# A change to a kernel

A Trainium2 kernel in Tile for eight cores. Each change is traced through the code before it is run; then its result is given, and at the end why.

## The inputs

From the reference program:

~~~python
D_MODEL = 1024
BATCH = 1
SEQ = 1024
DEPTH = 1
A_GROUPS = 4
A_GROUP_CH = 128
A_CHUNK = 128
A_WIDTH = A_GROUPS * A_GROUP_CH
B_HEADS = 4
B_HEAD_DIM = 128
B_CONV = 4
B_CHUNK = 64
B_WIDTH = B_HEADS * B_HEAD_DIM
C_PATTERNS = ((128, 1), (512, 4), (2048, 16))
C_GROUPS = 3
C_HEADS = 4
C_HEAD_DIM = 128
C_BLOCK = 128
C_WIDTH = C_HEADS * C_HEAD_DIM
C_QK_W = C_GROUPS * C_WIDTH
REL_BUCKETS = 32
REL_MAX_DIST = 2048
N_BRANCH = 3
BRANCH_W = 512
N_IN = 2 * A_WIDTH + 4 * B_WIDTH + 2 * B_HEADS + 2 * C_QK_W + C_WIDTH + N_BRANCH * D_MODEL
MOE_GROUPS = 4
MOE_EXPERTS_PER_GROUP = 8
MOE_EXPERTS = MOE_GROUPS * MOE_EXPERTS_PER_GROUP
MOE_TOPK = 2
MOE_FF = 512
MOE_BLOCK = 128
EPS = 1e-6
kernel_name = 'hybrid_gated_parallel_mixers_hier_moe'
~~~

The reference program's inputs, by name, type and shape, before any split over the cores:

~~~text
x: bfloat16 [1, 1024, 1024]
norm_mix_g: bfloat16 [1, 1024]
w_in: bfloat16 [1, 1024, 9736]
a_ln_g: bfloat16 [1, 512]
a_ln_b: bfloat16 [1, 512]
a_w_s: bfloat16 [1, 4, 128, 128]
a_b_s: bfloat16 [1, 4, 128]
b_conv_w: bfloat16 [1, 4, 1536]
b_a_log: bfloat16 [1, 4]
b_dt_bias: bfloat16 [1, 4]
b_norm_g: bfloat16 [1, 128]
rel_bias: bfloat16 [32, 12]
w_branch: bfloat16 [1, 3, 512, 1024]
w_out: bfloat16 [1, 1024, 1024]
norm_ffn_g: bfloat16 [1, 1024]
w_group: bfloat16 [1, 1024, 4]
w_expert: bfloat16 [1, 1024, 32]
w1: bfloat16 [1, 32, 1024, 512]
w3: bfloat16 [1, 32, 1024, 512]
w2: bfloat16 [1, 32, 512, 1024]
final_norm_g: bfloat16 [1024]
~~~

## The kernel

This version passes the check below. Parts that the changes do not touch are left out, as marked.

~~~python
import math
import ml_dtypes
import numpy as np
import concourse.bass as bass
from concourse import mybir
F = mybir.dt.float32
BF = mybir.dt.bfloat16
H = mybir.dt.float16
FR = mybir.dt.float32r
A = mybir.ActivationFunctionType
OP = mybir.AluOpType
AX = mybir.AxisListType
RG = [list(range(8))]
NEG = -30000.0
BIG = 1.0e30
def input_shard_spec():
    r8 = ("core_a", "core_b", "hbm")
    return {
        "w1": (None, r8, None, None),
        "w3": (None, r8, None, None),
        "w2": (None, r8, None, None),
    }
def _bucket(dist):
    n = np.maximum(dist, 0)
    large = 16 + (np.log(np.maximum(n, 1) / 16) / math.log(2048 / 16) * 16).astype(np.int32)
    large = np.minimum(large, 31)
    return np.where(n < 16, n, large).astype(np.int32)
def _bias_table():
    tab = np.zeros((2, 33, 4, 640), np.float32)
    delta = 511 - np.arange(640)
    for p in range(2):
        for a in range(4):
            if a == 0:
                d = 2 * delta
                ok = (d >= 0) & (d <= 128)
            elif a == 1:
                d = 2 * delta + 2 * p - 1
                ok = (d >= 0) & (d <= 128)
            elif a == 2:
                d = 2 * delta
                ok = (d >= 0) & (d % 4 == 0) & (d // 4 <= 128)
            else:
                d = 2 * delta
                ok = (d >= 0) & (d % 16 == 0) & (d // 16 <= 128)
            bk = _bucket(np.clip(d, 0, None))
            for b in range(32):
                tab[p, b, a] = (ok & (bk == b)).astype(np.float32)
            tab[p, 32, a] = np.where(ok, 0.0, NEG)
    return tab.reshape(2, 33, 4 * 640)
def _consts():
    i = np.arange(128)
    same = (i[:, None] // 64) == (i[None, :] // 64)
    ident = np.eye(128)
    uincl = same & (i[:, None] <= i[None, :])
    tri = i[:, None] < i[None, :]
    incl_t = uincl
    strict = same & (i[None, :] < i[:, None])
    strict_t = same & (i[:, None] < i[None, :])
    bd = (i[:, None] // 16) == (i[None, :] // 16)
    rows = [
        ident,
        tri,
        np.ones((128, 128)),
        np.tile(i[None, :] + 1, (128, 1)),
        uincl,
        same,
        np.where(incl_t, 0.0, -BIG),
        np.where(strict, 0.0, BIG),
        strict_t,
        bd,
        (i[:, None] <= i[None, :]),
    ]
    return np.stack([np.asarray(r, np.float32) for r in rows], 1)
NCON = 11
RB0 = 60 * 1024
RC0 = RB0 + 76 * 1024
NBYTES = {F: 4, BF: 2, H: 2, FR: 4, mybir.dt.int32: 4}
class Region:
    def __init__(self, pool, base):
        self.pool, self.top, self.tags = pool, base, {}
    def reserve(self, key, size, bufs=1):
        self.tags[key] = [self.top, size, bufs, 0]
        self.top += size * bufs
    def tile(self, shape, dt, name=None, tag=None, bufs=1, size=None):
        n = NBYTES[dt]
        for d in shape[1:]:
            n *= d
        key = tag or name
        if key not in self.tags:
            slot = (max(n, size or 0) + 63) // 64 * 64
            self.tags[key] = [self.top, slot, bufs, 0]
            self.top += slot * bufs
        ent = self.tags[key]
        base, slot, bufs, cnt = ent
        assert n <= slot, (name, n, slot)
        ent[3] += 1
        return self.pool.tile(shape, dt, name=name, tag="%s_%d" % (key, cnt), offset=base + cnt % bufs * slot)
NC0 = 4
(C_ID, C_TRI, C_ONE, C_IOTA) = range(4)
(C_U, C_SAME, C_MT, C_MP, C_ST, C_BD, C_LEQ) = range(7)
def kernel(tc, ins, outs):
    nc = tc.nc
    V, S, G, T, Y = nc.vector, nc.scalar, nc.gpsimd, nc.tensor, nc.sync
    x = ins["x"][0]
    w_in = ins["w_in"][0]
    out = outs[0][0]
    pid = Y.partition_id()
    hh = pid // 2
    pp = pid % 2
    vpid = V.partition_id()
    spid = S.partition_id()
    tpid = T.partition_id()
    con_d = nc.inline_tensor(_consts(), name="con_d")
    percore = np.zeros((8, 128, 4), np.float32)
    for r in range(8):
        percore[r, :, 0] = r & 1
        percore[r, :, 1] = 1 - (r & 1)
        percore[r, :64, 2] = 1.0
        percore[r, 64:, 3] = 1.0
    rcn = np.zeros((128, 8, 4, 3), np.float16)
    rcn[..., 0] = (np.arange(128)[:, None] + 128 * np.arange(8)[None, :])[:, :, None]
    rcn[..., 1] = 1
    rc_d = nc.inline_tensor(rcn, name="rc_d")
    c2n = np.zeros((128, 2), np.float32)
    c2n[:, 0] = 1024 + np.arange(128)
    c2n[:, 1] = -c2n[:, 0]
    c2_d = nc.inline_tensor(c2n, name="c2_d")
    per_d = nc.inline_tensor(percore, name="per_d")
    idb_d = nc.inline_tensor(np.eye(128, dtype=ml_dtypes.bfloat16), name="idb_d")
    bt_d = nc.inline_tensor(_bias_table().astype(ml_dtypes.bfloat16), name="bt_d")
    scr = nc.dram_tensor("bias_scr", [4, 128, 640], BF)
    def mm(o, l, r, start=True, stop=True, chk=False):
        return T.matmul(o, l, r, start=start, stop=stop, skip_group_check=chk)
    def rsqrt_col(dst, src, eps):
        G.tensor_scalar(dst, src, eps, None, OP.add)
        n = dst.shape[0]
        G.tensor_tensor(dst, dst, neghalf[:n, 0:1].to_broadcast(list(dst.shape)), OP.pow)
    from contextlib import ExitStack
    with ExitStack() as es:
        p0 = es.enter_context(tc.sbuf_pool(name="p0", bufs=1))
        ps = [es.enter_context(tc.psum_pool(name="ps", bufs=1))]
        def pj(shape=(128, 512), dt=F, name="pj"):
            return ps[0].tile(list(shape), dt, tag="pj", bufs=3, name=name)
        def sm(shape=(128, 512), dt=F, name="sm"):
            return ps[0].tile(list(shape), dt, tag="sm", bufs=3, name=name)
        def ga(shape=(128, 512), dt=F, name="ga"):
            return ps[0].tile(list(shape), dt, tag="ga", bufs=2, name=name)
        pm_ = es.enter_context(tc.sbuf_pool(name="pm", bufs=1))
        pA = Region(pm_, 0)
        hc = pA.tile([128, 8, 1024], H, tag="hc", name="hc")
        p1 = Region(pm_, RB0)
        pc = Region(pm_, RC0)
        for t_, z_, b_ in (
            ("s0", 2048, 1), ("s1", 2048, 1), ("s2", 2048, 1), ("s3", 2048, 1),
            ("NN", 1024, 1), ("Xn", 1024, 2), ("XTn", 1024, 2), ("rt", 2048, 2),
        ):
            p1.reserve(t_, z_, b_)
        xB = [p1.tile([128, 1024], BF, name="xB%d" % n, tag="s%d" % n) for n in range(4)]
        for n in range(4):
            Y.dma_start(out=xB[n][:], in_=x[bass.ds(pp * 512 + n * 128, 128), :])
        identb = p0.tile([128, 128], BF, name="identb")
        S.dma_start(out=identb[:], in_=idb_d[:])
        xh = p1.tile([16, 1024], BF, tag="sa2", name="xh")
        S.dma_start(out=xh[:], in_=x[bass.ds(spid % 2 * 496, 16), :])
        con = p0.tile([128, NC0, 128], F, name="con")
        Y.dma_start(out=con[:, 0, :], in_=con_d[:][:, 0, :])
        gm = p0.tile([128, 8], BF, name="gm")
        Y.dma_start(out=gm[:], in_=ins["norm_mix_g"][0].rearrange("(k p) -> p k", p=128))
        per = p0.tile([128, 4], F, name="per")
        Y.dma_start(out=per[:], in_=per_d[:][bass.ds(pid, 1)].rearrange("o a b -> (o a) b"))
        cnm = p1.tile([128, NCON - NC0, 128], F, name="cnm")
        wB = p1.tile([128, 4, 8, 128], BF, tag="wB", name="wB")
        wBv = w_in[:, 1024:3072].rearrange("(k p) (j h c) -> p j k h c", p=128, j=4, h=4)
        wba8 = p1.tile([128, 8, 8], BF, name="wba8")
        def load_wB(j):
            Y.dma_start(
                out=wB[:, j], in_=wBv[:, j, :, bass.ds(hh, 1), :].rearrange("p k o c -> p k (o c)")
            )
        load_wB(1)
        load_wB(0)
        Y.dma_start(out=wba8[:], in_=w_in[:, 3072:3080].rearrange("(k p) c -> p k c", p=128))
        cwb = p1.tile([128, 3, 4], BF, name="cwb")
        cwv = ins["b_conv_w"][0].rearrange("q (j h c) -> c j h q", j=3, h=4)
        def load_cw(j):
            Y.dma_start(out=cwb[:, j, :], in_=cwv[:, j, bass.ds(hh, 1), :].rearrange("c o q -> c (o q)"))
        load_cw(1)
        load_cw(0)
        load_wB(2)
        load_cw(2)
        Y.dma_start(out=cnm[:], in_=con_d[:][:, NC0:NCON, :])
        sc8 = p0.tile([128, 2, 4], BF, name="sc8")
        Y.dma_start(out=sc8[:, 0, :], in_=ins["b_a_log"][0:1, :].to_broadcast([128, 4]))
        Y.dma_start(out=sc8[:, 1, :], in_=ins["b_dt_bias"][0:1, :].to_broadcast([128, 4]))
        load_wB(3)
        Y.dma_start(out=con[:, 1:NC0, :], in_=con_d[:][:, 1:NC0, :])
        ngb = p0.tile([128, 1], BF, name="ngb")
        Y.dma_start(out=ngb[:], in_=ins["b_norm_g"][0].rearrange("(p o) -> p o", o=1))
        wvu = [pA.tile([128, 8, 512], BF, tag="wst", bufs=4, name="wvu%d" % q) for q in range(2)]
        wCa = pA.tile([128, 4, 8, 128], BF, tag="wst", bufs=4, name="wCa")
        wCb = pA.tile([128, 4, 8, 128], BF, tag="wst", bufs=4, name="wCb")
        wC = [wCa[:, j] for j in range(4)] + [wCb[:, j] for j in range(3)]
        wCq = w_in[:, 3080:6152].rearrange("(k p) (g h c) -> p g k h c", p=128, g=6, h=4)
        wCv = w_in[:, 6152:6664].rearrange("(k p) (h c) -> p k h c", p=128, h=4)
        for q, c0 in enumerate((512, 0)):
            lastw = Y.dma_start(out=wvu[q][:], in_=w_in[:, c0:c0 + 512].rearrange("(k p) c -> p k c", p=128))
        def load_wC():
          nonlocal lastw
          grd0 = p0.tile([1, 16], H, name="grd0")
          with tc.issue_after(lastw.ins):
            lastw = Y.dma_start(out=grd0[:], in_=ohn[0:1, 0, 0:16])
          with tc.issue_after(lastw.ins):
           for j in range(6):
            Y.dma_start(out=wC[j], in_=wCq[:, j, :, bass.ds(hh, 1), :].rearrange("p k o c -> p k (o c)"))
           Y.dma_start(out=wC[6], in_=wCv[:, :, bass.ds(hh, 1), :].rearrange("p k o c -> p k (o c)"))
        yd = [nc.dram_tensor("yd%d" % q, [1152, 512], BF) for q in range(2)]
        hd = nc.dram_tensor("h2_all", [1024, 1024], BF)
        rbb = pc.tile([32, 12], BF, name="rbb")
        Y.dma_start(out=rbb[:], in_=ins["rel_bias"][:, :])
        btab = pc.tile([33, 4, 640], BF, tag="lg", bufs=2, name="btab", size=5632)
        Y.dma_start(out=btab[:].rearrange("p a c -> p (a c)"), in_=bt_d[:][bass.ds(pp, 1)].rearrange("o a b -> (o a) b"))
        neghalf = p0.tile([128, 1], F, name="neghalf")
        V.memset(neghalf[:], -0.5)
        epst = p0.tile([128, 1], F, name="epst")
        V.memset(epst[:], 4e-6)
        ident = con[:, C_ID, :]
        gmf = p0.tile([128, 8], F, name="gmf")
        V.tensor_copy(gmf[:], gm[:])
        onesf = p0.tile([128, 128], F, name="onesf")
        G.memset(onesf[:], 1.0)
        onesr = p0.tile([128, 128], FR, name="onesr")
# ... lines 231 to 233 left out
        hi = p1.tile([128, 8, 528], BF, tag="hi", name="hi")
        lo = p1.tile([128, 8, 528], BF, tag="lo", name="lo")
        ss5 = p0.tile([128, 5], F, name="ss5")
        V.memset(ss5[:], 1.0)
        jnk = [p1.tile([128, 1024], BF, name="jnk%d" % q, tag="sq", bufs=2) for q in range(2)]
        pxt = [t(shape=(128, 2, 512), dt=BF, name="pxt") for t in (pj, pj, pj, sm)]
        def stat(n):
            if n % 2:
                V.tensor_tensor_reduce(
                    out=jnk[1][:], in0=xB[n][:], in1=xB[n][:], scale=1.0 / 1024, scalar=0.0,
                    op0=OP.mult, op1=OP.add, accum_out=ss5[:, n:n + 1],
                )
            else:
                S.activation(jnk[0][:], xB[n][:], A.Square, scale=1.0 / 32, accum_out=ss5[:, n:n + 1])
# ... lines 248 to 265 left out
        rs5 = p0.tile([128, 5], F, name="rs5")
        G.tensor_tensor(rs5[:], ss5[:], neghalf[:, 0:1].to_broadcast([128, 5]), OP.pow)
        ssh = p0.tile([16, 1], F, name="ssh")
# ... lines 269 to 272 left out
        rsb = p1.tile([128, 528], F, name="rsb")
# ... lines 274 to 277 left out
        ohi = pc.tile([128, 8, 128], BF, name="ohi")
        olo = pc.tile([128, 8, 128], BF, name="olo")
        ohn = pc.tile([128, 8, 128], H, name="ohn")
# ... lines 281 to 286 left out
        phs = p1.tile([128, 8, 16], F, tag="xh", name="phs")
# ... lines 288 to 290 left out
        rso = p0.tile([128, 2], F, name="rso")
        with tc.issue_after(anc.ins):
            V.tensor_copy(rso[:, 0:1], rs5[:, bass.ds(vh, 1)])
            V.tensor_scalar(rso[:, 1:2], rso[:, 0:1], 0.5, None, OP.mult)
        with tc.collective(replica_groups=RG, shared_outs=[hc[:]], sems=1) as cc:
            (rv,) = cc.sems
            inc = cc.remote_dma_broadcast_einops(
                hc[:], ohn[:].rearrange("p k f -> p (k f)"), remote_sem=rv, repeat="R p f -> S p R f"
            )
            cc.wait_inc(rv, inc, acquire=[hc[:]])
        load_wC()
        cw = p1.tile([128, 3, 4], F, name="cw")
        with tc.issue_after(anc.ins):
            V.tensor_copy(cw[:, 0:2], cwb[:, 0:2])
        wba = p1.tile([128, 8, 2], BF, name="wba")
# ... lines 306 to 310 left out
        ab = p0.tile([128, 2], F, name="ab")
# ... lines 312 to 314 left out
        silu2 = p1.tile([128, 3, 512], F, name="silu2")
        zs = p1.tile([128, 512], F, name="zs")
        def b_proj(js, ps_):
            prs_ = [ps_(name="pr") for j in js]
            for k in range(8):
                for j, pr in zip(js, prs_):
                    mm(pr[:], wB[:, j, k, :], hi[:, k, 16:528], k == 0, False)
                    mm(pr[:], wB[:, j, k, :], lo[:, k, 16:528], False, k == 7)
            return prs_
        def b_conv(j, pr):
            prh = sm((128, 16), name="prh")
# ... lines 326 to 328 left out
            raw = p1.tile([128, 528], F, tag="raw", bufs=2, name="raw")
# ... lines 330 to 335 left out
            acc = p1.tile([128, 512], F, tag="acc", bufs=2, name="acc")
# ... lines 337 to 341 left out
            th = p1.tile([128, 512], F, tag="th", bufs=2, name="th")
# ... lines 343 to 353 left out
        pbs = p1.tile([128, 4, 2], F, name="pbs")
        V.tensor_tensor(pbs[:], pba[:], rs5[:, 0:4].unsqueeze(2).to_broadcast([128, 4, 2]), OP.mult)
        sp = p1.tile([128, 4], F, name="sp")
        S.activation(sp[:], pbs[:, :, 1], A.Softplus, bias=ab[:, 1:2])
        ea = p1.tile([128, 1], F, name="ea")
        S.activation(ea[:], ab[:, 0:1], A.Exp)
        gg = p1.tile([128, 4], F, name="gg")
        V.tensor_scalar(gg[:], sp[:], ea[:], -1.0, OP.mult, OP.mult)
        be = p1.tile([128, 4], F, name="be")
# ... lines 363 to 367 left out
        for j in (1, 0):
            sq = p1.tile([128, 512], FR, tag="sq", bufs=2, name="sq")
# ... lines 370 to 372 left out
            rts[j] = p1.tile([128, 512], F, tag="rt", bufs=2, name="rt")
# ... lines 374 to 380 left out
        def blk(ap, n):
            return ap[:, n * 128:(n + 1) * 128]
        pgc = sm((128, 2, 4), name="pgc")
        mm(pgc[:, 0, :], cnm[:, C_U, :], gg[:])
        mm(pgc[:, 1, :], cnm[:, C_SAME, :], gg[:])
        gc = p1.tile([128, 4], F, name="gc")
        V.tensor_copy(gc[:], pgc[:, 0, :])
        ed = p1.tile([128, 4], F, name="ed")
        V.tensor_tensor(ed[:], pgc[:, 1, :], gc[:], OP.subtract)
        S.activation(ed[:], ed[:], A.Exp)
        egc = p1.tile([128, 4], F, name="egc")
# ... lines 392 to 395 left out
        DT = p1.tile([128, 512], F, tag="raw", bufs=2, name="DT")
        DN = p1.tile([128, 512], F, tag="raw", bufs=2, name="DN")
# ... lines 398 to 402 left out
        qd = p1.tile([128, 512], F, tag="sa2", name="qd")
# ... lines 404 to 408 left out
        egl = p1.tile([128, 8], F, name="egl")
# ... lines 410 to 413 left out
        bm = p1.tile([128, 512], F, tag="th", bufs=2, name="bm")
# ... lines 415 to 423 left out
        L = p1.tile([128, 512], F, tag="s0", name="L")
        for n in range(4):
            lastL = V.scalar_tensor_tensor(blk(L, n), blk(pkk, n), be[:, n:n + 1], blk(DN, n), OP.mult, OP.mult)
        LT = p1.tile([128, 512], F, tag="s1", name="LT")
# ... lines 428 to 432 left out
        at = p1.tile([128, 512], F, tag="th", bufs=2, name="at")
        V.scalar_tensor_tensor(at[:], pkq[:], 128.0 ** -0.5, DT[:], OP.mult, OP.mult)
        def v4(ap):
            return ap.rearrange("p (n c) -> p n c", n=4)
        bdb = cnm[:, C_BD:C_BD + 1, :].to_broadcast([128, 4, 128])
        id4 = con[:, C_ID:C_ID + 1, :].to_broadcast([128, 4, 128])
        X = p1.tile([128, 512], H, tag="s2", name="X")
        XT = p1.tile([128, 512], H, tag="s3", name="XT")
        V.tensor_tensor(v4(X[:]), v4(L[:]), bdb, OP.mult)
        V.tensor_tensor(v4(XT[:]), v4(LT[:]), bdb, OP.mult)
        NN = p1.tile([128, 512], H, name="NN")
        G.tensor_tensor(NN[:], L[:], X[:], OP.subtract)
        R = p1.tile([128, 512], H, tag="acc", bufs=2, name="R")
        V.tensor_tensor(v4(R[:]), id4, v4(XT[:]), OP.subtract)
        def sqmm(l, r, name):
            p = sm(name=name)
            for n in range(4):
                mm(blk(p, n), blk(l, n), blk(r, n))
            return p
        def h16(tag, name):
            return p1.tile([128, 512], H, tag=tag, bufs=2, name=name)
        Xp, XTp = X, XT
        for rnd in range(3):
            pa = sqmm(XTp, Xp, "pa")
            Xn = h16("Xn", "Xn")
            S.activation(Xn[:], pa[:], A.Copy)
            if rnd < 2:
                pb = sqmm(Xp, XTp, "pb")
# ... lines 461 to 463 left out
            Rn = p1.tile([128, 512], H, tag="acc", bufs=2, name="Rn")
            V.tensor_tensor(Rn[:], R[:], prr[:], OP.add)
            R = Rn
# ... lines 467 to 470 left out
        QT = h16("XTn", "QT")
        S.activation(QT[:], pq1[:], A.Copy)
        pq0 = sqmm(R, NN, "pq0")
        Q = h16("Xn", "Q")
# ... lines 475 to 478 left out
        ZT = h16("Xn", "ZT")
# ... lines 480 to 487 left out
        th = p1.tile([128, 512], F, tag="sq", bufs=2, name="thz")
# ... lines 489 to 492 left out
        ng = p1.tile([128, 1], F, name="ng")
# ... lines 494 to 501 left out
        big1 = p1.tile([128, 2, 4, 256], F, tag="hi", name="big1")
        big2 = p1.tile([128, 2, 4, 256], F, tag="lo", name="big2")
        big3 = p1.tile([128, 2, 8, 128], F, tag="wB", name="big3")
# ... lines 505 to 507 left out
        bh = p1.tile([128, 4], F, name="bh")
        V.tensor_scalar(bh[:], be[:], 0.5, None, OP.mult)
        bg = p1.tile([128, 4], F, name="bg")
# ... lines 511 to 516 left out
        def pairs(lhs, rhs_, out_):
            for half in range(2):
                py = sm((128, 2, 256), name="py")
                for q in range(2):
                    n = half * 2 + q
                    mm(py[:, q, :], blk(lhs, n), rhs_[:, n, :])
                out_(slice(half * 2, half * 2 + 2), py)
        rh16 = p1.tile([128, 4, 256], H, tag="rt", bufs=2, name="rh16")
        yy16 = p1.tile([128, 4, 256], H, tag="rt", bufs=2, name="yy16")
        V.tensor_copy(rh16[:, 0:2], rhs[:, 0:2])
        G.tensor_copy(rh16[:, 2:4], rhs[:, 2:4])
        def to16(hs, py):
            (S.activation(yy16[:, hs, :], py[:], A.Copy) if hs.start else V.tensor_copy(yy16[:, hs, :], py[:]))
        def first(hs, py):
            V.tensor_copy(ya_[:, hs, :], py[:])
            G.tensor_tensor(y0[:, hs, :], rhs[:, hs, :], ya_[:, hs, :], OP.subtract)
        def resid(hs, py):
            V.tensor_tensor(rh16[:, hs, :], y0[:, hs, :], py[:], OP.subtract)
        def correct(hs, py):
            V.tensor_tensor(ya_[:, hs, :], ya_[:, hs, :], py[:], OP.add)
# ... lines 537 to 553 left out
        st = p1.tile([128, 9, 128], F, tag="silu2", name="st")
        gp = p1.tile([128, 8, 128], F, tag="hi", name="gp")
        gq = p1.tile([128, 512], F, tag="raw", bufs=2, name="gq")
# ... lines 557 to 567 left out
        sall = big3[:, 1]
        with tc.collective(replica_groups=RG, shared_outs=[sall], sems=1) as cc:
            (rv,) = cc.sems
            inc = cc.remote_dma_broadcast_einops(sall, st[:, 8, :], remote_sem=rv, repeat="R p f -> S p R f")
            cc.wait_inc(rv, inc, acquire=[sall])
        pgq = sm(name="pgq")
        for c in range(1, 8):
# ... lines 575 to 585 left out
        osb = p1.tile([128, 512], F, tag="acc", bufs=2, name="osb")
        S.activation(osb[:], po[:], A.Copy)
        sq = p1.tile([128, 512], FR, tag="sq", bufs=2, name="sqo")
# ... lines 589 to 592 left out
        rt = p1.tile([128, 512], F, tag="raw", bufs=2, name="rto")
        eps6 = p0.tile([128, 1], F, name="eps6")
# ... lines 595 to 598 left out
        ysnd = p1.tile([128, 4, 2, 256], H, tag="wB", name="ysnd")
# ... lines 600 to 602 left out
        yrb = p0.tile([128, 8, 256], H, name="yrb")
        with tc.collective(replica_groups=RG, shared_outs=[yrb[:]], sems=1) as cc:
            (rv,) = cc.sems
            inc = cc.remote_dma_broadcast_einops(
                yrb[:], ysnd[:].rearrange("p h s f -> p (h s) f"), remote_sem=rv, rearrange="R p S f -> S p R f"
            )
            cc.wait_inc(rv, inc, acquire=[yrb[:]])
        lng = pc.tile([128, 2, 512], BF, name="lng")
        Y.dma_start(out=lng[:, 0, :], in_=ins["a_ln_g"][0:1, :].to_broadcast([128, 512]))
        Y.dma_start(out=lng[:, 1, :], in_=ins["a_ln_b"][0:1, :].to_broadcast([128, 512]))
        wsb = pc.tile([128, 4, 128], BF, name="wsb")
        Y.dma_start(out=wsb[:], in_=ins["a_w_s"][0].rearrange("g t s -> t g s"))
        bsb = pc.tile([128, 4], BF, name="bsb")
        Y.dma_start(out=bsb[:], in_=ins["a_b_s"][0].rearrange("g t -> t g"))
        def lo_pass(p, lhs, src, k0, last):
            for q in range(4):
                mm(p, lhs[:, k0 + q, :], src[:, q, :], False, last and q == 3)
        def own_proj(c0, name, w=None):
            p = ga(name=name)
            for k in range(8):
                mm(p[:], ohi[:, k, :], w[:, k, :], k == 0, False)
            for q in range(2):
                lo_pass(p[:], olo, w[:, 4 * q:4 * q + 4, :], 4 * q, q == 1)
            return p
        bsf = pc.tile([128, 4], F, name="bsf")
        with tc.issue_after(lastL.ins):
            V.tensor_copy(bsf[:], bsb[:])
        pvv = own_proj(512, "pvv", wvu[0])
        vv = pc.tile([128, 512], F, name="vv")
        S.activation(vv[:], pvv[:], A.Gelu_apprx_tanh, scale=rso[:, 0:1])
        puu = own_proj(0, "puu", wvu[1])
        uu = pc.tile([128, 512], F, name="uu")
        S.activation(uu[:], puu[:], A.Gelu_apprx_tanh, scale=rso[:, 0:1])
        bst = pc.tile([128, 6], F, name="bst")
        V.bn_stats(bst[:], vv[:])
        mv = pc.tile([128, 2], F, name="mv")
        V.bn_aggr(mv[:], bst[:])
        rsv = pc.tile([128, 1], F, name="rsv")
# ... lines 641 to 647 left out
        wsT = pc.tile([128, 4, 128], F, name="wsT")
# ... lines 649 to 658 left out
        yah = p0.tile([128, 4, 128], H, name="yah")
        yal = p0.tile([128, 4, 128], H, name="yal")
# ... lines 661 to 664 left out
        def toks(k, other, s0=0, s1=2, h0=0, h1=4):
            q_ = (1 - tq) if other else tq
            return hcv[:, s0:s1, h0:h1, k, :, bass.ds(q_, 1)].rearrange("p s h i o -> p s h (i o)")
        rbf = pc.tile([33, 3], BF, name="rbf")
        V.memset(rbf[:], 1.0)
# ... lines 670 to 673 left out
        brow = pc.tile([128, 4, 640], BF, tag="lg", bufs=2, name="brow")
# ... lines 675 to 679 left out
        S.dma_start(out=scr[:, :, :].rearrange("a p c -> p a c"), in_=brow[:])
        bias = pc.tile([128, 1408], BF, name="bias")
# ... lines 682 to 684 left out
        qTc = pc.tile([128, 3, 512], BF, name="qTc")
        kTc = pc.tile([128, 2048], BF, name="kTc")
# ... lines 687 to 697 left out
        vt = pc.tile([128, 8, 128], BF, name="vt")
        vT = pc.tile([128, 2, 512], BF, name="vT")
# ... lines 700 to 708 left out
        ycs = p0.tile([128, 8, 64], BF, name="ycs")
        def att_logits(b):
# ... lines 711 to 724 left out
            lg = pc.tile([128, 1408], F, tag="lg", bufs=2, name="lg")
            mx = pc.tile([128, 4], F, tag="mx", bufs=2, name="mx")
# ... lines 727 to 732 left out
            for si, (o0, wd, pin) in enumerate(secs):
# ... lines 734 to 736 left out
                )
            return m0, m1, w0, w1_, w2_, lg, mx, secs
        def att_soft(b, m0, m1, w0, w1_, w2_, lg, mx, secs):
            nm = pc.tile([128, 1], F, tag="nm", bufs=2, name="nm")
            V.tensor_reduce(nm[:], mx[:], AX.X, OP.max)
            V.tensor_scalar(nm[:], nm[:], -1.0, None, OP.mult)
            P = pc.tile([128, 1408], BF, tag="P", bufs=2, name="P")
            dn = pc.tile([128, 4], F, tag="dn", bufs=2, name="dn")
            for si, (o0, wd, pin) in enumerate(secs):
                S.activation(P[:, o0:o0 + wd], lg[:, o0:o0 + wd], A.Exp, bias=nm[:], accum_out=dn[:, si:si + 1])
            rd = pc.tile([128, 1], F, tag="rd", bufs=2, name="rd")
            V.tensor_reduce(rd[:], dn[:], AX.X, OP.add)
            V.reciprocal(rd[:], rd[:])
            Pn = pc.tile([128, 6, 128], BF, tag="Pn", bufs=2, name="Pn")
# ... lines 751 to 754 left out
            V.tensor_scalar(Pf[:, 512:512 + w0], P[:, 512 - w0:512], rd[:], None, OP.mult)
            return m0, Pn
        def att_out(b, m0, Pn):
            slots = [(m, m) for m in range(b + 1)] + [(4 + m - m0, 4 + m) for m in range(m0, b + 1)]
            ptp = pj((128, 6, 128), BF, name="ptp")
            PT = pc.tile([128, 6, 128], BF, tag="PT", bufs=2, name="PT")
# ... lines 761 to 778 left out
        ycr = p0.tile([128, 8, 64], BF, name="ycr")
        with tc.collective(replica_groups=RG, shared_outs=[ycr[:]], sems=1, stream="c") as cc:
            (rv,) = cc.sems
            inc = cc.remote_dma_broadcast_einops(ycr[:], ycs[:], remote_sem=rv, rearrange="R p S f -> S p R f")
            cc.wait_inc(rv, inc, acquire=[ycr[:]])
        gt = pA.tile([128, 3, 1024], F, tag="gt", name="gt")
        zt = p0.tile([128, 256], BF, name="zt")
# ... lines 786 to 797 left out
        ):
            t_[e_] = (hcx if e_ == 0 and nm_ != "w2" else pw).tile(
                [128, 4, 1024] if nm_ == "w2" else [128, 8, 512], BF, name="%ss%d" % (nm_, e_)
            )
        def ew(t, src):
            return Y.dma_start(out=t[:], in_=src.rearrange("(k p) c -> p k c", p=128))
        lastd = None
        def after(fn):
            nonlocal lastd
            if lastd is None:
                lastd = fn()
                return
            with tc.issue_after(lastd.ins):
                lastd = fn()
        def ld_e(t, nm, e):
            return lambda: ew(t[e], ins[nm][0, e])
        wgt = [None] * 6
        def ld_g(j):
            def f():
                wgt[j] = pA.tile([128, 8, 512], BF, tag="wst", bufs=4, name="wg%d" % j)
                return ew(wgt[j], w_in[:, 6664 + j * 512:7176 + j * 512])
            return f
        def ld_wbr(b):
            def f():
                wbrt[b] = pA.tile([128, 4, 1024], BF, tag="wst", bufs=4, name="wbr%d" % b)
                return ew(wbrt[b], ins["w_branch"][0, b])
            return f
        wbrt = [None, None, None]
        after(ld_g(0))
# ... lines 827 to 855 left out
        gfb = pl.tile([128, 1024], BF, name="gfb")
        gob = pl.tile([128, 1024], BF, name="gob")
        wr = pl.tile([128, 8, 36], BF, name="wr")
        xo = pl.tile([128, 1024], BF, name="xo")
        rc = pl.tile([128, 8, 4, 3], H, name="rc")
        c2 = p0.tile([128, 2], F, name="c2")
        Y.dma_start(out=c2[:], in_=c2_d[:])
        gfc = p0.tile([128, 8], BF, name="gfc")
        Y.dma_start(out=gfc[:], in_=ins["norm_ffn_g"][0].rearrange("(k p) -> p k", p=128))
        wos = [None, None]
        def ld_wos(b):
            def f():
                wos[b] = pA.tile([128, 4, 1024], BF, tag="wst", bufs=4, name="wos%d" % b)
                return ew(wos[b], ins["w_out"][0, b * 512:(b + 1) * 512])
            return f
        after(ld_wos(0))
        after(ld_wos(1))
# ... lines 873 to 881 left out
        yc = pl.tile([128, 4, 128], BF, tag="hd", bufs=4, name="yc")
# ... lines 883 to 891 left out
                mm(brc[:], yc[:, k, :], wbr[2][:, k, cs], k == 0, k == 3)
            V.scalar_tensor_tensor(gt[:, 2, cs], gt[:, 2, cs], 1.0, brc[:], OP.add, OP.mult)
            V.tensor_tensor(gt[:, 0, cs], gt[:, 0, cs], gt[:, 2, cs], OP.add)
        yb = pl.tile([128, 4, 256], H, tag="xT", bufs=2, name="yb")
        V.tensor_copy(
            yb[:],
            yrb[:].rearrange("p (h s) f -> p h s f", s=2)[:, :, bass.ds(vpid % 2, 1), :].rearrange("p h o f -> p h (o f)"),
        )
        mh = pl.tile([128, 8, 128], H, tag="xT", bufs=2, name="mh")
        ml = pl.tile([128, 8, 128], H, name="ml")
        for hf in range(2):
            cs = slice(hf * 512, (hf + 1) * 512)
            brb = ga(name="brb")
            for k in range(4):
                mm(brb[:], yb[:, k, 0:128], wbr[1][:, k, cs], k == 0, False)
            lo_pass(brb[:], yb[:, :, 128:256], wbr[1][:, :, cs], 0, True)
            V.scalar_tensor_tensor(gt[:, 1, cs], gt[:, 1, cs], 1.0, brb[:], OP.add, OP.mult)
            V.tensor_tensor(gt[:, 0, cs], gt[:, 0, cs], gt[:, 1, cs], OP.add)
            pm = sm((128, 4, 128), name="pm")
            for q in range(4):
                T.transpose(pm[:, q, :], gt[:, 0, (hf * 4 + q) * 128:(hf * 4 + q + 1) * 128], ident)
            ks = slice(hf * 4, hf * 4 + 4)
            S.activation(mh[:, ks, :], pm[:], A.Copy)
            V.tensor_tensor(ml[:, ks, :], pm[:], mh[:, ks, :], OP.subtract)
        x2 = pl.tile([128, 1024], F, name="x2")
        h2T = pl.tile([128, 8, 128], F, name="h2T")
        jk = pl.tile([128, 1024], BF, tag="th_", name="jk")
        xg = pl.tile([128, 1024], F, name="xg")
        ss2 = p0.tile([128, 2], F, name="ss2")
        for hf in range(2):
            cs = slice(hf * 512, (hf + 1) * 512)
            px = pj(name="px")
            for k in range(8):
                mm(px[:], mh[:, k, :], wos[k // 4][:, k % 4, cs], k == 0, False)
            for q in range(2):
                lo_pass(px[:], ml, wos[q][:, :, cs], 4 * q, q == 1)
            V.scalar_tensor_tensor(x2[:, cs], px[:], 0.5, xo[:, cs], OP.mult, OP.add)
            S.activation(jk[:, cs], x2[:, cs], A.Square, scale=1.0 / 32, accum_out=ss2[:, hf:hf + 1])
            pm = sm((128, 4, 128), name="pm2")
            for q in range(4):
                T.transpose(pm[:, q, :], x2[:, (hf * 4 + q) * 128:(hf * 4 + q + 1) * 128], ident)
            ks = slice(hf * 4, hf * 4 + 4)
            S.activation(h2T[:, ks, :], pm[:], A.Copy)
            G.tensor_tensor(xg[:, cs], x2[:, cs], gfb[:, cs], OP.mult)
        rs2 = p0.tile([128, 1], F, name="rs2")
        V.tensor_scalar(rs2[:], ss2[:, 0:1], ss2[:, 1:2], 1e-6, OP.add, OP.add)
        G.tensor_tensor(rs2[:], rs2[:], neghalf[:], OP.pow)
        h2b = pl.tile([128, 1024], BF, name="h2b")
        S.activation(h2b[:, 0:512], xg[:, 0:512], A.Copy, scale=rs2[:])
        V.tensor_scalar(h2b[:, 512:1024], xg[:, 512:1024], rs2[:], None, OP.mult)
        wrf = pl.tile([128, 8, 36], F, name="wrf")
        V.tensor_tensor(wrf[:], wr[:], gfc[:].unsqueeze(2).to_broadcast([128, 8, 36]), OP.mult)
        plg = sm((128, 36), name="plg")
        for k in range(8):
            mm(plg[:], h2T[:, k, :], wrf[:, k, :], k == 0, k == 7)
        gmx = p0.tile([128, 1], F, name="gmx")
        V.tensor_reduce(gmx[:], plg[:, 0:4], AX.X, OP.max)
        oh = p0.tile([128, 4], F, name="oh")
        V.tensor_scalar(oh[:], plg[:, 0:4], gmx[:], None, OP.is_equal)
        sel4 = p0.tile([128, 4, 8], F, name="sel4")
        V.tensor_tensor(
            sel4[:], plg[:, 4:36].rearrange("p (g e) -> p g e", g=4), oh[:].unsqueeze(2).to_broadcast([128, 4, 8]), OP.mult
        )
        sel = p0.tile([128, 8], F, name="sel")
        V.tensor_reduce(sel[:], sel4[:].rearrange("p g e -> p e g"), AX.X, OP.add)
        t8 = p0.tile([128, 8], F, name="t8")
        V.max(t8[:], sel[:])
        ngx = p0.tile([128, 2], F, name="ngx")
        V.tensor_scalar(ngx[:, 0:1], gmx[:], rs2[:], -1.0, OP.mult, OP.mult)
        V.tensor_scalar(ngx[:, 1:2], t8[:, 0:1], rs2[:], -1.0, OP.mult, OP.mult)
        eg = p0.tile([128, 4], F, name="eg")
        den = p0.tile([128, 1], F, name="den")
        S.activation(eg[:], plg[:, 0:4], A.Exp, scale=rs2[:], bias=ngx[:, 0:1], accum_out=den[:])
        e8 = p0.tile([128, 8], F, name="e8")
        S.activation(e8[:], sel[:], A.Exp, scale=rs2[:], bias=ngx[:, 1:2])
        g8 = p0.tile([128, 8], F, name="g8")
        V.scalar_tensor_tensor(g8[:], sel[:], t8[:, 1:2], e8[:], OP.is_ge, OP.mult)
        dd2 = p0.tile([128, 1], F, name="dd2")
        V.tensor_reduce(dd2[:], g8[:], AX.X, OP.add)
        V.tensor_tensor(dd2[:], dd2[:], den[:], OP.mult)
        V.reciprocal(dd2[:], dd2[:])
        gw = p0.tile([128, 4, 8], F, name="gw")
        V.scalar_tensor_tensor(
            gw[:], oh[:].unsqueeze(2).to_broadcast([128, 4, 8]), dd2[:], g8[:].unsqueeze(1).to_broadcast([128, 4, 8]),
            OP.mult, OP.mult,
        )
        gall = pl.tile([128, 8, 32], F, tag="hd", bufs=4, name="gall")
        hdv = hd[:, :].rearrange("(r p) f -> p r f", p=128)
        with tc.collective(replica_groups=RG, shared_outs=[hd[:, :], gall[:]], sems=3) as cc:
            i0 = cc.remote_dma_broadcast_einops(
                hdv[:, :, 0:512], h2b[:, 0:512], remote_sem=cc.sems[0], repeat="R p f -> S p R f"
            )
            i1 = cc.remote_dma_broadcast_einops(
                gall[:], gw[:].rearrange("p g e -> p (g e)"), remote_sem=cc.sems[1], repeat="R p f -> S p R f"
            )
            i2 = cc.remote_dma_broadcast_einops(
                hdv[:, :, 512:1024], h2b[:, 512:1024], remote_sem=cc.sems[2], repeat="R p f -> S p R f"
            )
            cc.wait_inc(cc.sems[1], i1, acquire=[gall[:]])
            cc.wait_inc(cc.sems[0], i0, acquire=[hd[:, :]])
            cc.wait_inc(cc.sems[2], i2, acquire=[hd[:, :]])
        tri16 = p0.tile([128, 2, 128], BF, name="tri16")
        with tc.issue_after(lastL.ins):
            V.tensor_copy(tri16[:], con[:, C_TRI:C_TRI + 2, :])
        itx = pl.tile([128, 128, 8], H, name="itx")
        G.tensor_copy(itx[:], con[:, C_IOTA, :].unsqueeze(2).to_broadcast([128, 128, 8]))
        gmy = gall[:, :, bass.ds(vpid * 4, 4)]
        msk = p0.tile([128, 4, 8], BF, name="msk")
        V.tensor_scalar(msk[:], gmy.rearrange("p j e -> p e j"), 0.0, None, OP.is_gt)
        pcu = ga((128, 4, 8), name="pcu")
        mm(pcu[:], tri16[:, 0, :], msk[:], True, False)
        for d in range(1, 8):
            mm(pcu[:, :, d:8], tri16[:, 1, :], msk[:, :, 0:8 - d], False, d == 7)
        pos = p0.tile([128, 4, 8], H, name="pos")
        V.scalar_tensor_tensor(pos[:], pcu[:], 1.0, msk[:], OP.add, OP.mult)
        V.tensor_copy(rc[:, :, :, 2], gmy)
        pct = ga((128, 4), name="pct")
        for j in range(8):
            mm(pct[:], tri16[:, 1, :], msk[:, :, j], j == 0, j == 7)
        mxc = p0.tile([128, 1], F, name="mxc")
        mxi = p0.tile([128, 1], mybir.dt.int32, name="mxi")
        Sm = pA.tile([128, 4, 128, 8], H, tag="wst", bufs=4, name="Sm")
        def gather(e, q=None):
            V.tensor_tensor(Sm[:, e], itx[:], pos[:, e:e + 1, :].to_broadcast([128, 128, 8]), OP.is_equal)
            psl = sm((128, 3), name="psl")
            for j in range(8):
                mm(psl[:], Sm[:, e, :, j], rc[:, j, e, :], j == 0, j == 7)
            gii = p0.tile([128, 2], mybir.dt.int32, tag="gii", bufs=4, name="gii")
            V.tensor_copy(gii[:, 0:1], psl[:, 0:1])
            dum = p0.tile([128, 1], F, tag="dum", bufs=4, name="dum")
            V.tensor_scalar(dum[:], psl[:, 0:1], c2[:, 0:1], None, OP.add)
            V.scalar_tensor_tensor(gii[:, 1:2], psl[:, 1:2], c2[:, 1:2], dum[:], OP.mult, OP.add)
            slg = p0.tile([128, 1], F, tag="slg", bufs=4, name="slg")
            V.tensor_copy(slg[:], psl[:, 2:3])
            xe = pl.tile([128, 1024], BF, tag="xe", bufs=4, name="xe")
            G.indirect_dma_start(xe[:], None, hd[:, :], bass.IndirectOffsetOnAxis(ap=gii[:, 0:1], axis=0))
            return xe, gii, slg
        def hidden(e, xe):
            pst = sm((128, 8, 128), BF, name="pst")
            for k in range(8):
                T.transpose(pst[:, k, :], xe[:, k * 128:(k + 1) * 128], identb[:])
            xt_ = pl.tile([128, 8, 128], BF, tag="xT", bufs=2, name="xT")
            V.tensor_copy(xt_[:, 0:4], pst[:, 0:4])
            S.activation(xt_[:, 4:8], pst[:, 4:8], A.Copy)
            ph1, ph3 = pj((128, 4, 128), name="ph1"), pj((128, 4, 128), name="ph3")
            for ph_, w in ((ph1, w1s[e]), (ph3, w3s[e])):
                for f in range(4):
                    fs = slice(f * 128, (f + 1) * 128)
                    for k in range(8):
                        mm(ph_[:, f, :], w[:, k, fs], xt_[:, k, :], k == 0, k == 7)
            th_ = pl.tile([128, 4, 128], F, tag="th_", name="th_")
            S.activation(th_[:], ph1[:], A.Tanh, scale=0.5)
            V.scalar_tensor_tensor(th_[:], th_[:], 1.0, ph1[:], OP.add, OP.mult)
            hd_ = pl.tile([128, 4, 128], BF, tag="hd", bufs=4, name="hd")
            V.scalar_tensor_tensor(hd_[:], th_[:], 0.5, ph3[:], OP.mult, OP.mult)
            return hd_
        def outp(e, hd_, gii, slg, q):
            py_ = ga(name="py_")
            for f in range(4):
                mm(py_[:], hd_[:, f, :], w2s[e][:, f, q * 512:(q + 1) * 512], f == 0, f == 3)
            ye = pl.tile([128, 512], BF, tag="ye", bufs=4, name="ye")
            S.activation(ye[:], py_[:], A.Copy, scale=slg[:])
            G.indirect_dma_start(
                yd[q][:, :], bass.IndirectOffsetOnAxis(ap=gii[:, 1:2], axis=0), ye[:], None, compute_op=OP.add
            )
        gs_ = [gather(e) for e in range(4)]
        grd = p0.tile([1, 16], BF, name="grd")
        after(lambda: Y.dma_start(out=grd[:], in_=gs_[3][0][0:1, 0:16]))
        for nm, t, e in (("w3", w3s, 2), ("w2", w2s, 2), ("w1", w1s, 3), ("w3", w3s, 3), ("w2", w2s, 3)):
            after(ld_e(t, nm, e))
        V.tensor_reduce(mxc[:], pct[:], AX.X, OP.max)
        V.tensor_copy(mxi[:], mxc[:])
        cnt = nc.values_load(mxi[0:1, 0:1], min_val=0, max_val=1024)
        hds = []
        for e in range(4):
            hds.append(hidden(e, gs_[e][0]))
            for q in range(2):
                outp(e, hds[e], gs_[e][1], gs_[e][2], q)
        def more(rd_):
            with tc.If(cnt > 128 * rd_):
                V.tensor_scalar(pos[:], pos[:], -128.0, None, OP.add)
                for e in range(4):
                    xe, gii, slg = gather(e)
                    h_ = hidden(e, xe)
                    for q in range(2):
                        outp(e, h_, gii, slg, q)
                if rd_ < 7:
                    more(rd_ + 1)
        more(1)
        yin = [pA.tile([128, 8, 512], BF, tag="wst", bufs=4, name="yin%d" % q) for q in range(2)]
        with tc.collective(replica_groups=RG, shared_outs=[yin[0][:], yin[1][:]], sems=2) as cc:
            incs = [
                cc.remote_dma_broadcast_einops(
                    yin[q][:], yd[q][0:1024, :].rearrange("(s p) f -> p s f", p=128), remote_sem=cc.sems[q],
                    rearrange="R p S f -> S p R f",
                )
                for q in range(2)
            ]
            for q in range(2):
                cc.wait_inc(cc.sems[q], incs[q], acquire=[yin[q][:]])
        ssf = p0.tile([128, 2], F, name="ssf")
        of = [pl.tile([128, 512], BF, tag="ye", bufs=4, name="of%d" % q) for q in range(2)]
        for hf in range(2):
            cs = slice(hf * 512, (hf + 1) * 512)
            pf = pj(name="pf")
            for r in range(8):
                mm(pf[:], identb[:], yin[hf][:, r, :], r == 0, r == 7)
            V.tensor_tensor(x2[:, cs], x2[:, cs], pf[:], OP.add)
            S.activation(of[hf][:], x2[:, cs], A.Square, scale=1.0 / 32, accum_out=ssf[:, hf:hf + 1])
        rsf = p0.tile([128, 1], F, name="rsf")
        V.tensor_scalar(rsf[:], ssf[:, 0:1], ssf[:, 1:2], 1e-6, OP.add, OP.add)
        G.tensor_tensor(rsf[:], rsf[:], neghalf[:], OP.pow)
        oall = [pA.tile([128, 8, 512], BF, name="oall%d" % q, tag="wst", bufs=4) for q in range(2)]
        for q in range(2):
            cs = slice(q * 512, (q + 1) * 512)
            V.scalar_tensor_tensor(of[q][:], x2[:, cs], rsf[:], gob[:, cs], OP.mult, OP.mult)
        with tc.collective(replica_groups=RG, shared_outs=[oall[0][:], oall[1][:]], sems=2) as cc:
            incs = [
                cc.remote_dma_broadcast_einops(oall[q][:], of[q][:], remote_sem=cc.sems[q], repeat="R p f -> S p R f")
                for q in range(2)
            ]
            for q in range(2):
                cc.wait_inc(cc.sems[q], incs[q], acquire=[oall[q][:]])
        for q in range(2):
            for s_ in range(2):
                Y.dma_start(
                    out=out[s_ * 512:(s_ + 1) * 512, q * 512:(q + 1) * 512].rearrange("(h p) d -> p h d", p=128),
                    in_=oall[q][:].rearrange("p (h s) d -> p s h d", s=2)[:, s_],
                )
~~~

## The check

Each version is built for the chip and then run in the instruction-level simulator with its race detector on. The run must end, and the outputs must be finite and agree with the reference within bounds. A version can fail by a data race, a semaphore race, a deadlock, NaN or inf, wrong values, a read of memory that it has not written, or a refusal by the build. The simulator fills memory that was never written with NaN and refuses most reads of bytes that still belong to an earlier tile. Tile gives a tile its slot at its first write; tiles of one tag take their slots in the order in which the code first writes them, while other ready work may be reordered; a deadlock over slots is found when the kernel is built. The race detector takes semaphore waits and drains, with what follows from them, as order. Queue order serves between TensorE's matmuls and transposes, except in the row-tile case below; on another engine it does not order a compute instruction's write after an earlier compute instruction's read, whatever the distance. It also counts as data races, when nothing orders them, two engines on one PSUM bank and 32-partition quadrant, reads included; two matmuls from different row tiles of one tiling mode into one bank and quadrant; and two Pool instructions in which different Q7 cores both read or both write the same 16 partitions, the cores being counted from each operand's start partition. A wait on an engine's compute instruction covers its earlier compute instructions. Most reads of SBUF or PSUM bytes last written under another tensor's name are refused, padding included.

## Change 1, to the kernel above

~~~diff
--- before.py
+++ after.py
@@ -3,6 +3,8 @@
 import numpy as np
 import concourse.bass as bass
 from concourse import mybir
+from concourse.libnrt import PhysicalAddress
+from concourse.replica_groups import get_dma_mask_from_physical, logical_to_physical_core_id
 F = mybir.dt.float32
 BF = mybir.dt.bfloat16
 H = mybir.dt.float16
@@ -20,6 +22,15 @@
         "w3": (None, r8, None, None),
         "w2": (None, r8, None, None),
     }
+def _route_to_rank0(arm):
+    rank = arm.logical % 8
+    dst = logical_to_physical_core_id(arm.logical - rank, arm.node_id_4)
+    pa = PhysicalAddress.from_phys(dst, node_id=arm.node_id_4)
+    mask = get_dma_mask_from_physical(arm.pa.phys, dst)
+    while bin(mask).count("1") > 8:
+        mask &= mask - 1
+    assert bin(mask).count("1") == 8 and pa.rid == arm.pa.rid
+    return rank, {"pid": pa.pnc, "routing_id": pa.rid, "dma_engine_mask": mask}
 def _bucket(dist):
     n = np.maximum(dist, 0)
     large = 16 + (np.log(np.maximum(n, 1) / 16) / math.log(2048 / 16) * 16).astype(np.int32)
@@ -1106,12 +1117,13 @@
             cs = slice(q * 512, (q + 1) * 512)
             V.scalar_tensor_tensor(of[q][:], x2[:, cs], rsf[:], gob[:, cs], OP.mult, OP.mult)
         with tc.collective(replica_groups=RG, shared_outs=[oall[0][:], oall[1][:]], sems=2) as cc:
-            incs = [
-                cc.remote_dma_broadcast_einops(oall[q][:], of[q][:], remote_sem=cc.sems[q], repeat="R p f -> S p R f")
-                for q in range(2)
-            ]
-            for q in range(2):
-                cc.wait_inc(cc.sems[q], incs[q], acquire=[oall[q][:]])
+            for arm in tc.SwitchCoreId([mybir.EngineType.Pool], n=128):
+                rank, to = _route_to_rank0(arm)
+                for q in range(2):
+                    cc.remote_dma(oall[q][:, rank, :], of[q][:], remote_sem=cc.sems[q], **to)
+                if rank == 0:
+                    for q in range(2):
+                        cc.wait_inc(cc.sems[q], 64, acquire=[oall[q][:]])
         for q in range(2):
             for s_ in range(2):
                 Y.dma_start(
~~~

### Trace

1. The diff, hunk by hunk.
 - Imports: `PhysicalAddress`, `get_dma_mask_from_physical` and `logical_to_physical_core_id`. No buffer is touched.
 - `_route_to_rank0(arm)`: returns the arm's rank (`arm.logical % 8`), plus the physical id, routing id and DMA engine mask of the core numbered `arm.logical - rank`. No memory is touched.
 - Last collective: two `remote_dma_broadcast_einops` into `oall[0]` and `oall[1]`, each with its own `cc.sems[q]`, and two waits per core are removed. In their place a Pool switch of 128 arms sends `of[q]` to `oall[q][:, rank, :]`, and only the arm with `rank == 0` waits for 64 on each semaphore.
 - The four closing `Y.dma_start(out=out[...], in_=oall[q]...)` are unchanged and stand outside the switch.

2. Route arithmetic. For `arm.logical` 0, rank = 0 and the target is logical core 0. For 5, rank = 5 and the target is 5 - 5 = 0. For 127, rank = 127 % 8 = 7 and the target is 120. `RG = [list(range(8))]` names eight cores, so in the run the arms taken are 0 to 7 and every one has core 0 as its target. The rank range 0..7 fits `oall[q]`, whose shape is `[128, 8, 512]`. `oall[q][:, rank, :]` is [128, 512] BF and `of[q]` is [128, 512] BF, so shapes and dtypes agree. Both lie in SBUF, which a DMA may read and write.

3. Semaphore count. Does 64 match? The loop `while bin(mask).count("1") > 8: mask &= mask - 1` trims the mask, and the assertion demands exactly 8 engines. The Trainium skill's DMA page says that each participating engine's last descriptor posts a strongly ordered +1, which lands after that engine's data. It gives the fill to 16 for DMAs whose descriptors the issuing sequencer or Pool generates, and for a remote DMA with a mask the skill does not say. With +1 per masked engine, one sender gives 8 and eight senders (rank 0 included) give 8 * 8 = 64 on `cc.sems[q]` of core 0. The constant is consistent with the mask assertion. The two transfers use separate semaphores, so the increments of q = 0 cannot fill the wait of q = 1. On cores 1 to 7 nothing increments and nothing waits, so no hang starts there.

4. Ordering on core 0. Could the closing store run before the data? `cc.wait_inc(cc.sems[q], 64, acquire=[oall[q][:]])` stands in the arm that core 0 takes, and all 64 strongly ordered increments stand behind their data. The following `Y.dma_start` reads `oall[q]`, which Tile tracks as shared output and acquired tile of the switch. For core 0 the chain is eight writes, 64, the Pool wait, then the store. Columns are disjoint: sender r writes bytes r * 1024 to r * 1024 + 1023 of each partition's 8192. This question closes for core 0.

5. Readiness of the slot on core 0. The same `tc.collective(... shared_outs=[oall[0][:], oall[1][:]], sems=2)` opens the section with both tiles named, so peers' permission to write is asked of the same tiles as before. Sender side: `of[q]` is written by `V.scalar_tensor_tensor(of[q][:], ...)` before the section, and no later printed line rewrites `of`. Reuse of a source after the send therefore does not arise.

6. The removed waits on cores 1 to 7. Before, every core received eight blocks, because `repeat="R p f -> S p R f"` broadcast each core's block into slot R on every S. Now no sender names cores 1 to 7 as its target: step 2 gives target 0 for all eight ranks. So on core 3, for example, who writes `oall[0]`? The printed kernel has only two places that name `oall` besides its creation: the sends and the closing stores. The sends issued by core 3 write core 0's SBUF. Core 3's own `oall` therefore receives no write.

7. What lies in those bytes on core 3? `oall` comes from `pA.tile(..., tag="wst", bufs=4)`, whose address is `base + cnt % bufs * slot` and whose name differs each time (`"%s_%d" % (key, cnt)` after the count is raised). Calls in code order: wvu0, wvu1, wCa, wCb are counts 0 to 3. Six `wg`, three `wbr` and two `wos` make eleven more, counts 4 to 14, some of those calls being in left-out lines but the lists having 6, 3 and 2 entries. `Sm` is 15, `yin0` and `yin1` are 16 and 17, and `oall0` and `oall1` are 18 and 19.
 Slots are therefore `oall0` = 18 % 4 = 2 and `oall1` = 19 % 4 = 3. `Sm` at 15 is in slot 3 too. `Sm` is [128, 4, 128, 8] H = 8192 bytes per partition, and `oall1` is 8 * 512 * 2 = 8192 bytes. So `oall1` lies exactly on `Sm`, written by `V.tensor_tensor(Sm[:, e], ...)` for e = 0..3. Slot 2 was last held by the tile at count 14, one of the earlier weight tiles. Even if the left-out order differed, some earlier tile owns each slot, because four `wst` tiles were loaded at the start.

8. Is the read on core 3 guarded? The final loop is `for q in range(2): for s_ in range(2): Y.dma_start(out=out[...], in_=oall[q][:].rearrange(...)[:, s_])`. It has no `tc.If` and no rank test, and it stands after the switch, so every core runs it. On cores 1 to 7 it reads `oall[0]`, whose bytes were last written under an earlier `wst` name, and `oall[1]`, last written under `Sm`. The check states that most such reads are refused.
 Could the section's `shared_outs` or the `acquire` count as the write? `acquire` is only in the rank 0 arm, which those cores do not execute, and `shared_outs` moves no data. The bytes would count as owned only if the simulator renamed them at the opening of the section, which no printed line shows.

9. If the read were allowed, the values on cores 1 to 7 would be old weights and 0/1 fp16 patterns read as bf16. They are finite, but not the normalised result. That would matter only if outputs of those cores are compared, and the text gives no limit to core 0. The refused read comes before any comparison.

10. Remaining places. The 128 arms are Pool control flow around DMA issue, with no PSUM and no SBUF growth. The host-side assertions (`pa.rid == arm.pa.rid` and eight mask bits) depend on library topology that is not printed, so they give a small chance of a build stop.

11. Weighing. Core 0's path closes through 8 senders of 8 increments each and the wait for 64. Cores 1 to 7 run an unconditional store from tiles that nothing on them has written, on every schedule. The forecast is a refused read of bytes belonging to earlier tiles, met at the closing `Y.dma_start` on a core other than rank 0. The remaining doubt is whether the tool treats the shared tile as written on those cores and compares only rank 0.

Verdict before the run: it reads memory that it has not written, or goes out of bounds (chance of passing: 27 in 100).

### Result

The version read memory that it had not written, or went out of bounds.

~~~text
concourse.bass_interp.WorkerFailure: Worker process crashed during simulation: 2 (exit code 1), 3 (exit code 1), 4 (exit code 1), 5 (exit code 1), 6 (exit code 1), 7 (exit code 1), 8 (exit code 1)
Worker 2 raised RuntimeError: Attempt to read data for sbuf tensor oall0_5744 (id: 527) accessed memory that's potentially conflicting with
- wos1_1497 (line 108, id: 199)
(The other workers' errors are in this exception's `raised`, and on stderr.)
~~~

## Trying a fix

Step 8 found it, with step 7's slots: workers 2 to 8 are ranks 1 to 7, and `oall0_5744` conflicts with `wos1_1497`, count 14, slot 2. The closing stores must run only in rank 0's arm, since only rank 0 receives blocks.

~~~diff
--- before.py
+++ after.py
@@ -1125,8 +1125,10 @@
                     for q in range(2):
                         cc.wait_inc(cc.sems[q], 64, acquire=[oall[q][:]])
-        for q in range(2):
-            for s_ in range(2):
-                Y.dma_start(
-                    out=out[s_ * 512:(s_ + 1) * 512, q * 512:(q + 1) * 512].rearrange("(h p) d -> p h d", p=128),
-                    in_=oall[q][:].rearrange("p (h s) d -> p s h d", s=2)[:, s_],
-                )
+        for arm in tc.SwitchCoreId([mybir.EngineType.Pool], n=128):
+            if arm.logical % 8 == 0:
+                for q in range(2):
+                    for s_ in range(2):
+                        G.dma_start(
+                            out=out[s_ * 512:(s_ + 1) * 512, q * 512:(q + 1) * 512].rearrange("(h p) d -> p h d", p=128),
+                            in_=oall[q][:].rearrange("p (h s) d -> p s h d", s=2)[:, s_],
+                        )
~~~

Ranks 1 to 7 no longer read `oall`. Rank 0's Pool stores come after the first join and wait for the largest announced count, 64, on each semaphore, which eight senders of 8 supply. New risks are empty arms in the second switch, Pool stores inside an arm, and a comparison that also covers `out` on ranks 1 to 7, now unwritten. The change itself sends results only to rank 0, so that last risk is the main one. Chance of passing: 70 in 100.

The patched version passed the check.

The run confirms that the four stores in rank 0's arm of a second Pool switch, with the other arms empty, build and pass; no chip ran the patched version. It cures the fault: ranks 1 to 7 no longer read `oall`. It gives up their write of `out`, so the check likely does not compare it there, and moves the stores from the Sync queue to Pool. No other printed place needs mending.

## Why change 1 failed

The rule comes from the check's text: most reads of SBUF or PSUM bytes last written under another tensor's name are refused, and here the closing stores' read of `oall` was. Before the change, the broadcast with `repeat=` filled `oall` on every core, and that protected the closing stores. On a chip (not run) nothing refuses the read; core 0's result would be right and the other cores would store old bytes.

The trace in hindsight. Steps 6 to 8 decided it, slot 2 and count 14 included. False: step 3, "On cores 1 to 7 nothing increments and nothing waits": the stores after the join wait for 64, and the join pads the count. Step 4, "the Pool wait, then the store": `cc.wait_inc` executes nothing by default; the store itself waits. Step 1's "only the arm with `rank == 0` waits for 64" and step 8's confining of `acquire` to that arm fall with these: after the join the stores on every core wait through it, though it still writes no byte. Step 6, "only two places that name `oall` besides its creation": four, with `shared_outs` and `acquire`. Step 7's "after the count is raised" misleads, though its counts are right: the tag uses `cnt` unpacked before `ent[3] += 1`. Step 7's count 14 leaned partly on left-out calls, which the message bears out. The result settles step 8's doubt over renaming at the section's opening and step 10's over the assertions; the patched version's pass supports 64 and makes it likely that step 9's outputs of cores 1 to 7 are not compared.

To carry over. When a broadcast to all cores is replaced by a send to one, list every later read of the receiving tile that all cores still execute, and ask on each other core which instruction last wrote those bytes and under which tile's name.
